# A change to a kernel

A Trainium2 kernel in Tile. Each change is traced through the code before it is run; then its result is given, and at the end why.

## The inputs

From the reference program:

~~~python
D_MODEL = 1024
BATCH = 1
SEQ = 256
DEPTH = 1
POOL_WINDOWS = (2, 4, 8, 16)
POOL_GROUPS = 4
POOL_GC = 64
POOL_W = POOL_GROUPS * POOL_GC
M_HEADS = 4
M_DH = 64
M_W = M_HEADS * M_DH
M_CONV = 4
M_CHUNK = 128
A_HEADS = 8
A_DH = 64
A_W = A_HEADS * A_DH
MOBA_BLOCK = 256
MOBA_TOPK = 3
Q_BLOCK = 128
MIX_W = POOL_W + M_W + A_W
OFF_MQK = POOL_W
OFF_MV = OFF_MQK + 2 * M_W
OFF_MO = OFF_MV + M_W
OFF_MI = OFF_MO + M_W
OFF_MF = OFF_MI + M_HEADS
OFF_A = OFF_MF + M_HEADS
IN_W = OFF_A + 3 * A_W
D_FF = 2816
FFN_CONV = 3
EPS = 1e-6
DEPTH_2 = 2
N_MIXERS = 3
REL_BUCKETS = 32
REL_EXACT = REL_BUCKETS // 2
REL_MAX_DIST = 128
ATTN_HEADS = 16
HEAD_DIM = D_MODEL // ATTN_HEADS
NSA_KV_HEADS = 4
NSA_QPG = ATTN_HEADS // NSA_KV_HEADS
CMP_STRIDE = 16
CMP_LEN = 2 * CMP_STRIDE
CMP_HIDDEN = 2 * HEAD_DIM
SEL_BLOCK = 64
SEL_COUNT = 16
NSA_WINDOW = 512
NSA_QBLOCK = 64
NSA_IN = ATTN_HEADS * HEAD_DIM + 6 * NSA_KV_HEADS * HEAD_DIM + 3 * ATTN_HEADS
HGRN_HEADS = 8
HGRN_CHUNK = 64
def setup_inputs(seed=0):
    out = dict(first_inputs(seed))
    for name, value in second_inputs(seed + 1).items():
        if name != "x":
            out[name + "_2"] = value
    return out
def setup_inputs(seed=0):
    import zlib
    import numpy as np
    out = dict(_drawn_inputs(seed))
    spreads = {}
    factors = {'ln1_g': 3.637,
     'm_b_i': 64.0,
     'm_norm_g': 8.0,
     'a_q_g': 8.0,
     'a_k_g': 8.0,
     'ln2_g': 4.077,
     'nsa_cmp_pos_2': 3.972,
     'hgrn_norm_gain_2': 25.229,
     'hgrn_lb_2': 3.053}
    for name, (base, spread) in spreads.items():
        noise = np.random.default_rng([zlib.crc32(name.encode()), seed]).standard_normal(out[name].shape)
        drawn = base * np.exp(spread * noise) if base else spread * noise
        out[name] = __import__('jax').numpy.asarray(drawn.astype(out[name].dtype))
    for name, factor in factors.items():
        out[name] = (out[name] * factor).astype(out[name].dtype)
    return out
~~~

## The kernel

This version passes the check below. Parts that the changes do not touch are left out, as marked.

~~~python
import math
import numpy as np
import concourse.bass as bass
import concourse.tile as tile
from concourse import mybir
F32 = mybir.dt.float32
F32R = mybir.dt.float32r
U32 = mybir.dt.uint32
AF = mybir.ActivationFunctionType
ALU = mybir.AluOpType
AX = mybir.AxisListType
PSUM = bass.MemoryType.PSUM
P = 128
S = 256
D = 1024
DFF = 2816
NEG = -1e30
ALPHA = 4.0 ** 0.25
PRI = 200
NH = 3
def _bucket(dist):
    n = np.maximum(dist, 0)
    nf = np.maximum(n, 1).astype(np.float64)
    large = 16 + np.floor(np.log(nf / 16.0) / math.log(8.0) * 16.0 + 1e-9).astype(np.int64)
    return np.where(n < 16, n, np.minimum(large, 31))
_CONST = {}
def _add(name, a):
    a = np.asarray(a, np.float32)
    full = np.zeros((P, int(np.prod(a.shape[1:]))), np.float32)
    full[: a.shape[0]] = a.reshape(a.shape[0], -1)
    _CONST[name] = full
def _make_constants():
    i = np.arange(P)
    _add("ident", np.eye(P))
    _add("mask1", np.concatenate([np.zeros((P, P)), np.where(i[None, :] <= i[:, None], 0.0, NEG)], axis=1))
    _add("cmaskT", np.where(i[:, None] <= i[None, :], 0.0, NEG))
# ... lines 37 to 58 left out
_COFF = {}
_CARR = []
# ... lines 61 to 65 left out
    _CARR.append(np.concatenate([_CONST[n] for n in _names], axis=1))
def kern(tc, A, out, upto=99, dbg=None):
    nc = tc.nc
    from contextlib import ExitStack
    ctx = ExitStack()
    with ctx:
        _kern(ctx, tc, nc, A, out, upto, dbg)
def _kern(ctx, tc, nc, A, out, upto, dbg):
    V, ACT, PE, POOL = nc.vector, nc.scalar, nc.tensor, nc.gpsimd
    cp = ctx.enter_context(tc.tile_pool(name="cp", bufs=1))
    wp = ctx.enter_context(tc.tile_pool(name="wp", bufs=4))
    xp = ctx.enter_context(tc.tile_pool(name="xp", bufs=2))
    pp = ctx.enter_context(tc.tile_pool(name="pp", bufs=4, space=PSUM))
    _n = [0]
    def nm(s):
        _n[0] += 1
        return f"{s}_{_n[0]}"
    def new_x(rms=False):
        t = xp.tile([P, D + 1], F32, tag="x", bufs=3, name=nm("x"))
        if rms:
            POOL.memset(t[:, D : D + 1], 32.0 * 1e-6 ** 0.5)
        return t
    x0 = []
    def load_x(tt):
        x0.append(new_x(True))
        nc.sync.dma_start(x0[tt][:, :D], A["x"][tt * P : (tt + 1) * P, :])
    load_x(0)
    cst = {0: cp.tile([P, P], F32, name="ident")}
    nc.sync.dma_start(cst[0], A["consts0"])
    def load_consts(i, pool, **kw):
        cst[i] = pool.tile([P, _CARR[i].shape[1]], F32, name=nm("cst"), **kw)
        nc.sync.dma_start(cst[i], A[f"consts{i}"])
    def C(name, rows=P):
        i, o, w = _COFF[name]
        return cst[i][:rows, o : o + w]
    units, held_units = [], set()
    def unit(kind, ap, shape):
        units.append((kind, ap, shape))
    def a_units(w, c0, n, kind="A"):
        for j in range(n):
            unit(kind, w[:, c0 + 256 * j : c0 + 256 * j + 256].rearrange("(k p) c -> p k c", p=P), [8, 256])
    def b_units(w, js):
        for j in js:
            unit("D", w[256 * j : 256 * j + 256, :].rearrange("(k p) c -> p k c", p=P), [2, 1024])
    def narrow(w, c0, n):
        unit("n", w[:, c0 : c0 + n].rearrange("(k p) c -> p k c", p=P), [8, n])
    def ffn_units(wg, cg, wu, cu, wd, nh=NH):
        for j in range(11):
            a_units(wg, cg + 256 * j, 1, "A" if j else "B")
            a_units(wu, cu + 256 * j, 1, "A" if j else "B")
            if j:
                if j > 11 - nh:
                    held_units.add(len(units))
                b_units(wd, [j - 1])
        held_units.add(len(units))
        b_units(wd, [10])
    pool_halves = set()
    def on_pool(a, step=1):
        pool_halves.update(range(2 * a, 2 * len(units), step))
    W = A["w_in"]
# ... lines 126 to 135 left out
    for li in range(2):
        ffn_units(A["ffn1_w_gate_2"][li], 0, A["ffn1_w_up_2"][li], 0, A["ffn1_w_down_2"][li])
        if li == 0:
            W = A["nsa_w_in_2"]
# ... lines 140 to 150 left out
        else:
            W = A["hgrn_w_in_2"]
# ... lines 153 to 159 left out
    PF, SP = 3, 5
    nxt = [0]
    hold = [None, 0]
    def load(i):
        if i >= len(units) or i in raws:
            return
        kind, ap, shape = units[i]
        t = wp.tile([P] + shape, F32, tag="raw", bufs=3, name=nm("raw"))
        if kind == "c":
            for lh in range(2):
                nc.sync.dma_start(t[64 * lh : 64 * lh + 64],
                                  A["nsa_cmp_w1_2"][ap, lh * 16 : lh * 16 + 16].rearrange("l d e -> d l e"))
        elif i < 2:
            for c in range(2):
                nc.sync.dma_start(t[:, 4 * c : 4 * c + 4], ap[:, 4 * c : 4 * c + 4])
        else:
            nc.sync.dma_start(t, ap)
        raws[i] = t
    def do_split(j):
# ... lines 179 to 183 left out
        raw = raws[i]
# ... lines 185 to 192 left out
        if kind == "n":
            w = wp.tile([P, h, 2, shape[1]], F32R, tag="hi", bufs=6, name=nm("hi"))
# ... lines 195 to 198 left out
        hi = pool.tile([P] + shape, F32R, tag="hi", bufs=b, name=nm("hi"))
        lo = pool.tile([P] + shape, F32R, tag=f"lo{c}", bufs=b // 2, name=nm("lo"))
# ... lines 201 to 203 left out
    def get():
        j = nxt[0]
        nxt[0] += 1
        for i in range(j // 2, j // 2 + PF + 1):
            load(i)
        for n in range(j, j + SP + 1):
            do_split(n)
        r = halves[j]
        halves[j] = None
        return r
    ident = C("ident")
    vecs = {}
    def load_vecs(parts):
        r0 = 0
        st = xp.tile([P, P], F32, tag="vst", bufs=1, name=nm("vst"))
# ... lines 219 to 223 left out
        ps = pp.tile([P, 512], F32, tag="acc1", bufs=2, name=nm("vps"))
        PE.transpose(ps[:, :P], st, ident)
        vt = cp.tile([P, n], F32, name=nm("vec"))
        V.tensor_copy(vt, ps[:, :n])
        r0 = 0
        for name, a in parts:
            vecs[name] = vt[:, r0 : r0 + a.shape[0]]
            r0 += a.shape[0]
    def all_vecs():
        load_vecs(
            [
                ("pool_scale", A["pool_scale"].rearrange("o (c p) -> (o c) p", p=P)),
                ("m_conv", A["m_conv"].rearrange("j (c p) -> (j c) p", p=P)),
                ("aqg", A["a_q_g2"]),
                ("akg", A["a_k_g2"]),
                ("lb", A["hgrn_lb_2"].rearrange("i (c p) -> (i c) p", p=P)),
            ]
        )
        for j in range(3):
            load_vecs([(f"ffn_conv{j}", A["ffn_conv"][j : j + 1].rearrange("o (c p) -> (o c) p", p=P))])
    def row_bc(ap, n, tag, bufs=1, pool=None):
        t = (pool or xp).tile([P, n], F32, tag=tag, bufs=bufs, name=nm("bc"))
        nc.sync.dma_start(t, ap.partition_broadcast(P))
        return t
    def psa():
        return pp.tile([P, 512], F32, tag="a", bufs=2, name=nm("psa"))
    def psb():
        return pp.tile([P, 512], F32, tag="b", bufs=2, name=nm("psb"))
    def psS(n="psS"):
        return pp.tile([P, 512], F32, tag="acc0", bufs=2, name=nm(n))
    def psT(n="psT"):
        return pp.tile([P, 512], F32, tag="acc1", bufs=2, name=nm(n))
    def v4(ps):
        return ps.rearrange("p (t s c) -> p t s c", t=2, s=2)
    def run(g):
        while True:
            try:
                next(g)
            except StopIteration as e:
                return e.value
    def drive(bulk, chains, n):
        for _ in bulk:
            for c in chains:
                for _ in range(n):
                    next(c, None)
    def end(*chains):
        chains = list(chains)
        while chains:
            chains = [c for c in chains if next(c, chains) is not chains]
    def gA(XT, alloc=None):
        r = []
        for c in range(2):
            hi, lo = get()
            ps = (alloc or psa)()
            r.append(ps)
            for k in range(8):
                PE.matmul(ps, hi[:, k, :], XT[:, k].rearrange("p t s c -> p (t s c)"), start=(k == 0), stop=False)
                PE.matmul(v4(ps)[:, :, 1, :], lo[:, k, :], XT[:, k, :, 0, :], start=False, stop=(k == 7))
            yield
        return r
    def mmA(XT, alloc=None):
        return run(gA(XT, alloc))
    def mmB_first(XT):
        ws, banks = [], [psa(), psa()]
        r = [[b[:, 256 * n : 256 * n + 256] for b in banks] for n in range(2)]
        for tt in range(2):
            for n in range(4):
                if tt == 0:
                    ws.append(get())
                hi, lo = ws[n]
                o = r[n // 2][tt]
                for k in range(4):
                    K = 4 * (n % 2) + k
                    PE.matmul(o, XT[:, K, tt, 0, :], hi[:, k, :], start=(K == 0), stop=False)
                    PE.matmul(o, XT[:, K, tt, 0, :], lo[:, k, :], start=False, stop=False)
                for k in range(4):
                    K = 4 * (n % 2) + k
                    PE.matmul(o, XT[:, K, tt, 1, :], hi[:, k, :], start=False, stop=(K == 7))
        return r
    def evA(pool, ps, scale=None, tag="z", bufs=None, out=None):
        z = out if out is not None else pool.tile([P, 2, 256], F32, tag=tag, name=nm("z"), **({} if bufs is None else {"bufs": bufs}))
        for c in range(2):
            s = pool.tile([P, 2, P], F32, tag="evs", bufs=2, name=nm("evs"))
            p4 = v4(ps[c])
            zc = z[:, c].rearrange("p (t c) -> p t c", t=2)
            if scale is None:
                ACT.activation(s, p4[:, :, 1, :], AF.Copy)
                V.tensor_tensor(zc, p4[:, :, 0, :], s, ALU.add)
            else:
                ACT.activation(s, p4[:, :, 1, :], AF.Copy, scale=scale)
                V.scalar_tensor_tensor(zc, p4[:, :, 0, :], scale, s, ALU.mult, ALU.add)
        return z
    def gB(XT):
        r = [psa(), psa()]
        for kh in range(2):
            hi, lo = get()
            n = hi.shape[2]
            for tt in range(2):
                for k in range(4):
                    K = 4 * kh + k
                    o = r[tt][:, :n]
                    PE.matmul(o, XT[:, K, tt, 0, :], hi[:, k, :], start=(K == 0), stop=False)
                    PE.matmul(o, XT[:, K, tt, 0, :], lo[:, k, :], start=False, stop=False)
                    PE.matmul(o, XT[:, K, tt, 1, :], hi[:, k, :], start=False, stop=(K == 7))
            yield
        return r
    def mmN(XT, n, pool, tag, bufs=1):
        pr = psa()
        for kh in range(2):
            w, _ = get()
            for k in range(4):
                K = 4 * kh + k
                PE.matmul(pr[: 2 * n], w[:, k].rearrange("p s c -> p (s c)"), XT[:, K].rearrange("p t s c -> p (t s c)"),
                          start=(K == 0), stop=(K == 7))
        r = pool.tile([2 * n, 2, 2, P], F32, tag=tag, bufs=bufs, name=nm("nr"))
        ACT.activation(r, v4(pr[: 2 * n]), AF.Copy)
        ps = psa()
        for tt in range(2):
            for s in range(2):
                PE.matmul(ps[:, n * tt : n * tt + n], r[:, tt, s, :], C(f"two{n}", 2 * n), start=(s == 0), stop=(s == 1))
        return ps[:, : 2 * n].rearrange("p (t c) -> p t c", t=2)
    def mmD(acc, H, k, w, tts, first, last, hfs=(0, 1)):
        hi, lo = w
        for tt in tts:
            for hf in hfs:
                cs = slice(hf * 512, (hf + 1) * 512)
                o = acc[tt][hf]
                PE.matmul(o, H[:, k, tt, 0, :], hi[:, 0, cs], start=first, stop=False)
                PE.matmul(o, H[:, k, tt, 0, :], lo[:, 0, cs], start=False, stop=False)
                PE.matmul(o, H[:, k, tt, 1, :], hi[:, 0, cs], start=False, stop=last)
    def new_acc(tt):
        return [(psS, psT)[tt]("acc") for _ in range(2)]
    def newXT():
        return xp.tile([P, 8, 2, 2, P], F32R, tag="XT", bufs=2, name=nm("XT"))
    def split_to(hi, lo, src):
        ACT.activation(hi, src, AF.Copy)
        V.tensor_tensor(lo, src, hi.bitcast(F32), ALU.subtract)
    def split_T(XT, k, z):
        split_to(XT[:, k, :, 0, :], XT[:, k, :, 1, :], z.rearrange("p (t c) -> p t c", t=2))
    def to_XT(XT, tt, x, k0=0, nk=8):
        for q in range(0, nk, 4):
            w = min(4, nk - q)
            ps = psb()
            for j in range(w):
                PE.transpose(ps[:, j * P : (j + 1) * P], x[:, (q + j) * P : (q + j + 1) * P], ident)
            ks = slice(k0 + q, k0 + q + w)
            split_to(XT[:, ks, tt, 0, :], XT[:, ks, tt, 1, :], ps[:, : w * P].rearrange("p (a b) -> p a b", a=w))
    mhalf = cp.tile([P, 16], F32, name="mhalf")
    V.memset(mhalf, -0.5)
    ACT.activation(cp.tile([P, 1], F32, name="warm"), mhalf[:, 0:1], AF.Square)
    def rsqrt(src, n, eps):
        r = xp.tile([P, 16], F32, tag="rsr", bufs=4, name=nm("rsr"))
        if eps:
            v = xp.tile([P, 16], F32, tag="rsv", bufs=4, name=nm("rsv"))
            POOL.tensor_scalar(v[:, :n], src, float(eps), None, ALU.add)
            src = v[:, :n]
        POOL.tensor_tensor(r[:, :n], src, mhalf[:, :n], ALU.pow)
        return r[:, :n]
    def rms_tile(tt, x, g, XT):
        ss = xp.tile([P, 1], F32, tag="ss", bufs=4, name=nm("ss"))
        y = xp.tile([P, D + 1], F32, tag="r", bufs=2, name=nm("r"))
        ACT.activation(y, x, AF.Square, scale=1.0 / 32, accum_out=ss)
        rs = rsqrt(ss, 1, 0)
        for hf in range(2):
            cs = slice(hf * 512, (hf + 1) * 512)
            V.scalar_tensor_tensor(y[:, cs], x[:, cs], rs, g[:, cs], ALU.mult, ALU.mult)
        to_XT(XT, tt, y[:, :D])
    def load_gb(g, b):
        t = xp.tile([P, 2, D], F32, tag="gb", bufs=1, name=nm("gb"))
        nc.sync.dma_start(t[:, 0, :], g.partition_broadcast(P))
        if b is not None:
            nc.sync.dma_start(t[:, 1, :], b.partition_broadcast(P))
        return t
    def ln_tile(tt, x, acc, gb, XT, final=False):
        y = new_x()
        r = xp.tile([P, D + 1], F32, tag="r", bufs=2, name=nm("r"))
        st = xp.tile([P, 4], F32, tag="st", bufs=4, name=nm("st"))
        for hf in range(2):
            cs = slice(hf * 512, (hf + 1) * 512)
            V.scalar_tensor_tensor(r[:, cs], x[:, cs], ALPHA, acc[hf], ALU.mult, ALU.add, accum_out=st[:, hf : hf + 1])
        V.tensor_scalar(st[:, 2:3], st[:, 0:1], st[:, 1:2], 1.0 / (32 * D), ALU.add, ALU.mult)
        V.tensor_scalar(r[:, D : D + 1], st[:, 2:3], 32.0, 32.0 * 1e-5 ** 0.5, ALU.mult, ALU.add)
        V.tensor_scalar(st[:, 3:4], st[:, 2:3], 32.0, None, ALU.mult)
        jk = xp.tile([P, D + 1], mybir.dt.bfloat16, tag="jk", bufs=1, name=nm("jk"))
        var = xp.tile([P, 1], F32, tag="ss", bufs=4, name=nm("var"))
        ACT.activation(jk, r, AF.Square, bias=st[:, 2:3], scale=-1.0 / 32, accum_out=var)
        rs = rsqrt(var, 1, 0)
        for hf in range(2):
            cs = slice(hf * 512, (hf + 1) * 512)
            V.scalar_tensor_tensor(y[:, cs], r[:, cs], st[:, 3:4], gb[:, 0, cs], ALU.subtract, ALU.mult)
        for hf in range(2):
            cs = slice(hf * 512, (hf + 1) * 512)
            V.scalar_tensor_tensor(y[:, cs], y[:, cs], rs, gb[:, 1, cs], ALU.mult, ALU.add)
        if final:
            nc.sync.dma_start(out[tt * P : (tt + 1) * P, :], y[:, :D])
        else:
            to_XT(XT, tt, y)
        return y
    def add_tile(tt, x, acc):
        y = new_x(True)
        for hf in range(2):
            cs = slice(hf * 512, (hf + 1) * 512)
            V.tensor_tensor(y[:, cs], acc[hf], x[:, cs], ALU.add)
        return y
    def ffn(XT, conv, half, finish):
        with tc.tile_pool(name=nm("ff"), bufs=2) as fp:
            nh = 2 if conv else NH
            hold[:] = fp, 2 * nh
            pend, held = None, []
            def conv_z(z, c0):
                y = fp.tile([P, 2, 256], F32, tag="cy", bufs=2, name=nm("cy"))
                for c in range(2):
                    w = [vecs[f"ffn_conv{j}"][:, c0 + c : c0 + c + 1] for j in range(3)]
                    V.tensor_scalar(y[:, c], z[:, c], w[2], None, ALU.mult)
                    V.scalar_tensor_tensor(y[:, c, 1:], z[:, c, :-1], w[1], y[:, c, 1:], ALU.mult, ALU.add)
                    V.scalar_tensor_tensor(y[:, c, 2:], z[:, c, :-2], w[0], y[:, c, 2:], ALU.mult, ALU.add)
                return y
            def z_of(pool, ps, c0):
                return conv_z(evA(pool, ps, tag="cz", bufs=2), c0) if conv else evA(pool, ps)
            def turn(src):
                pt = psa()
                for tt in range(2):
                    for c in range(2):
                        PE.transpose(pt[:, 256 * c + 128 * tt : 256 * c + 128 * tt + 128], src[:, tt, c * P : (c + 1) * P], ident)
                return pt.rearrange("p (c t) -> p c t", c=2)
            def times(h, a, b):
                if half:
                    V.scalar_tensor_tensor(h, a, 0.5, b, ALU.mult, ALU.mult)
                else:
                    V.tensor_tensor(h, a, b, ALU.mult)
            for j in range(11):
                sg = fp.tile([P, 2, 256], F32, tag="sg", name=nm("sg"))
# ... lines 456 to 458 left out
                if j == 0 and conv:
                    zs = []
                    for n, ps in enumerate((pg, pu)):
                        zt = fp.tile([P, 2, 256], F32, tag="cz", bufs=2, name=nm("zt"))
                        for tt in range(2):
                            ACT.activation(zt[:, tt], ps[tt][:, 0:256], AF.Copy)
                        zs.append(conv_z(turn(zt), 22 * n))
                    ACT.activation(sg, zs[0], AF.Silu)
                    times(h, sg, zs[1])
                elif j == 0:
# ... lines 469 to 471 left out
                    h = turn(sg)
                else:
                    zg = z_of(fp, mmA(XT), 2 * j)
                    ACT.activation(sg, zg, AF.Silu)
                    times(h, sg, z_of(fp, mmA(XT, psb), 22 + 2 * j))
                H = fp.tile([P, 2, 2, 2, P], F32R, tag="H", bufs=3, name=nm("H"))
                split_to(H[:, :, :, 0, :], H[:, :, :, 1, :], h.rearrange("p c (t x) -> p c t x", t=2))
                if j == 1:
                    acc = [new_acc(0), new_acc(1)]
                if j:
                    for c in range(2):
                        if j <= 11 - nh:
                            mmD(acc, pend, c, get(), (0, 1), j == 1 and c == 0, False)
                        else:
                            held.append((pend, c, get()))
                pend = H
            held += [(pend, c, get()) for c in range(2)]
            for tt in range(2):
                for hfs in ((0,), (1,)) if tt else ((0, 1),):
                    for n, (h, c, w) in enumerate(held):
                        mmD(acc, h, c, w, (tt,), False, n == len(held) - 1, hfs)
                finish(tt, acc[tt])
    def first_mix(XT, MT, W):
        with tc.tile_pool(name="m1", bufs=1) as mp:
            d = {}
            def sm(n="sm"):
                return mp.tile([P, 2, 4], F32, tag=nm("sm"), name=nm(n))
            def qk_m():
                pv, po = mmB_first(XT)
                d["va"] = va = mp.tile([P, 2, 4, 65], F32, name="va")
                POOL.memset(va, 1.0)
                d["so"] = so = mp.tile([P, 2, 256], F32, name="so")
# ... lines 504 to 510 left out
                for u in range(2):
                    z = evA(mp, (yield from gA(XT)), tag="t2", bufs=4)
                    y = mp.tile([P, 2, 256], F32, tag="t2", bufs=4, name=nm("my"))
# ... lines 514 to 518 left out
                    q = mp.tile([P, 2, 256], F32, tag=f"mT{u}", name=nm("mT"))
                    ACT.activation(q, y, AF.Silu)
                    if u == 1:
                        V.tensor_scalar(q, q, 0.125, None, ALU.mult)
                    mT.append(q)
                d["qT"], d["kT"] = mT
            def bulk_m():
                d["gt"] = gt = mp.tile([P, 2, 8], F32, name="gt")
                bif = row_bc(A["m_bif"], 8, "bif", pool=mp)
                V.tensor_tensor(gt, mmN(XT, 8, mp, "t2", 4), bif[:, None, :].broadcast_to([P, 2, 8]), ALU.add)
                yield
            def bulk_p():
                ps = yield from gA(XT)
                d["zp"] = zp = mp.tile([P, 2, 272], F32, tag="zp", name="zp")
                POOL.memset(zp[:, :, 0:16], 0.0)
                evA(mp, ps, out=zp[:, :, 16:272])
            def bulk_a(u):
                d["zq", u] = zq = evA(mp, (yield from gA(XT)), tag="zq", bufs=2)
                sq = mp.tile([P, 2, 256], F32, tag="t2", bufs=4, name=nm("asq"))
# ... lines 538 to 544 left out
                ss = mp.tile([P, 2, 8], F32, tag="ass", bufs=2, name=nm("ass"))
                V.tensor_copy(ss[:, 0, :], pq[:, 0:8])
                kn = mp.tile([P, 2, 4, 64], F32, tag="kn", bufs=1, name=nm("kn"))
                ks = mp.tile([P, 2, 4, 64], F32, tag="ks", bufs=1, name=nm("ks"))
# ... lines 549 to 555 left out
                d["rq", u] = rq = mp.tile([P, 8], F32, tag="rq", bufs=2, name=nm("rq"))
                V.tensor_scalar(rq, rs[:, 0:8], 0.125, None, ALU.mult)
                d["kn", u] = kn = mp.tile([P, 8, 64], F32, tag="kn", bufs=1, name=nm("kn"))
                V.tensor_tensor(kn, ks.rearrange("p t h d -> p (t h) d"), rs[:, 8:16, None].broadcast_to([P, 8, 64]), ALU.mult)
                d["vv", u] = vv = mp.tile([P, 2, 256], F32, tag="vv", bufs=2, name=nm("vv"))
                for tt in range(2):
                    ACT.activation(vv[:, tt], pv[tt][:, 0:256], AF.Copy)
            def mlstm():
# ... lines 564 to 586 left out
                er = mp.tile([4, 4, P], F32, tag="t2", bufs=4, name="er")
                V.tensor_copy(er, pr[0:4, :].rearrange("p (a b) -> p a b", a=4))
                yield
                mr = mp.tile([4, 2, P], F32, name="mr")
                rr = mp.tile([4, 4, P], F32, name="rr")
                for tt in range(2):
                    V.tensor_tensor_scan(mr[:, tt, :], er[:, tt, :], er[:, tt, :], -3e38, ALU.max, ALU.max)
                m1 = mp.tile([4, 1], F32, name="m1c")
# ... lines 595 to 603 left out
                rc = mp.tile([P, 4, 4], F32, name="rcol")
# ... lines 605 to 610 left out
                DT = mp.tile([P, 4, 2, P], F32, name="DT")
# ... lines 612 to 631 left out
                wk = mp.tile([P, 4], F32, name="wk")
# ... lines 633 to 638 left out
                kw = mp.tile([P, 4, 64], F32, name="kw")
# ... lines 640 to 646 left out
                cs_ = mp.tile([P, 2, 130], F32, name="cst1")
                V.tensor_copy(cs_, pcs[:, 0:260].rearrange("p (a b) -> p a b", a=2))
                yield
                aa = mp.tile([P, 4], F32, name="aa")
# ... lines 651 to 655 left out
                nd = mp.tile([P, 2, 4, 65], F32, name="nd")
# ... lines 657 to 675 left out
                dm = mp.tile([P, 8], F32, name="dm")
# ... lines 677 to 679 left out
                hc = mp.tile([P, 8, 64], F32, name="hc")
                V.tensor_tensor(hc, n8[:, :, 0:64], dm[:, :, None].broadcast_to([P, 8, 64]), ALU.mult)
                yield
                sq = mp.tile([P, 8, 64], F32, tag="t2", bufs=4, name="hsq")
                ACT.activation(sq, hc, AF.Square, scale=0.125)
                ss = mp.tile([P, 8], F32, tag="hss", bufs=2, name=nm("hss"))
# ... lines 686 to 693 left out
            def pooling():
                zp, rcc = d["zp"], C("rc").rearrange("p (a b) -> p a b", a=2)
                s2, s4 = [mp.tile([P, 2, 272], F32, tag="L", bufs=2, name=nm("sw")) for _ in range(2)]
                s8 = mp.tile([P, 272], F32, tag="LT", bufs=2, name="s8")
                dd = mp.tile([P, 2, 256], F32, tag="t2", bufs=4, name="dd")
# ... lines 699 to 710 left out
                po = mp.tile([P, 2, 256], F32, tag="t2", bufs=4, name="po")
# ... lines 712 to 717 left out
            def att(u):
                zq, kn, rq, vv = [d[n, u] for n in ("zq", "kn", "rq", "vv")]
                kT2 = mp.tile([P, 2, 256], F32, tag="kT2", bufs=2, name=nm("kT2"))
# ... lines 721 to 727 left out
                oo = mp.tile([P, 2, 4, 64], F32, tag="oo", bufs=1, name=nm("oo"))
                Ls, lls = [], []
                def scores(hp):
                    L = mp.tile([P, 2, 384], F32, tag="L", bufs=2, name=nm("L"))
                    mx = mp.tile([P, 2, 2], F32, tag="mx", bufs=2, name=nm("mx"))
                    ll = mp.tile([P, 2, 2], F32, tag="ll", bufs=2, name=nm("ll"))
                    Ls.append(L)
                    lls.append(ll)
                    for i in range(2):
# ... lines 737 to 745 left out
                        nb = mp.tile([P, 2], F32, tag="nb", bufs=2, name=nm("nb"))
# ... lines 747 to 753 left out
                def values(hp):
                    L, ll = Ls[hp], lls[hp]
                    V.reciprocal(ll, ll)
                    LT = mp.tile([P, 2, 384], F32, tag="LT", bufs=2, name=nm("LT"))
# ... lines 758 to 785 left out
            wpl = mp.tile([P, 2, P], F32, name="wpl")
# ... lines 787 to 791 left out
            gqk = mp.tile([P, 1], F32, name="gqk")
# ... lines 793 to 795 left out
            M = mlstm()
# ... lines 797 to 807 left out
    def nsa_mix(XT, MT, W):
        with tc.tile_pool(name="m2", bufs=1) as mp:
            d, biases = {}, {}
            load_consts(3, mp, tag="E", bufs=3)
            def load_bias(i):
                if i < 8:
                    b = mp.tile([P, 2, 384], F32, tag="bias", bufs=3, name=nm("bias"))
                    nc.sync.dma_start(b, toep[2 * i : 2 * i + 2].rearrange("h p j -> p h j"))
                    biases[i] = b
            for i in range(3):
                load_bias(i)
            pos = mp.tile([P, 2, 32], F32, name="posT")
            pst = mp.tile([64, 64], F32, tag="pcx", bufs=1, name="pst")
            nc.sync.dma_start(pst, A["nsa_cmp_pos_2"])
            w2 = mp.tile([P, 2, 2, 64], F32, tag="E", bufs=3, name="cw2")
# ... lines 823 to 825 left out
            def blocks():
# ... lines 827 to 835 left out
                for kv in range(2):
                    z = evA(mp, (yield from gA(XT)), tag="zq", bufs=2)
                    blk = mp.tile([P, 16, 2, 2, 15], F32, tag="QS", bufs=2, name=nm("blk"))
# ... lines 839 to 845 left out
            def hidden(kv):
                ph = psS()
                for l in range(16):
                    if l % 8 == 0:
                        w1, _ = get()
                    PE.matmul(ph[:, 0:60], w1[:, l % 8, :], d["blk"][kv][:, l].rearrange("p c r n -> p (c r n)"),
                              start=(l == 0), stop=(l == 15))
                d["hid", kv] = hid = mp.tile([P, 4, 16], F32, tag=f"hid{kv}", name=nm("hid"))
                V.memset(hid, 0.0)
                ACT.activation(hid[:, :, 0:15], ph[:, 0:60].rearrange("p (g n) -> p g n", g=4), AF.Gelu_apprx_tanh)
            kc = mp.tile([P, 4, 2, 16], F32, name="kc")
            vblk = mp.tile([P, 4, 4, 64], F32, name="vblk")
            def compressed():
# ... lines 859 to 866 left out
                hrep = mp.tile([P, 4, 4, 32], F32, tag="T", bufs=2, name="hrep")
# ... lines 868 to 879 left out
            KH = mp.tile([P, 4, 2, 256], F32R, name="KH")
            KL = mp.tile([P, 4, 2, 256], F32R, name="KL")
            def keys(br):
                z = evA(mp, (yield from gA(XT)), tag="zq", bufs=2)
                for r in range(2):
                    rs = slice(64 * r, 64 * r + 64)
                    for o in (r, 1 - r):
                        ACT.activation(KH[64 * o : 64 * o + 64, r::2, br, :], z[rs], AF.Copy)
                        V.tensor_tensor(KL[64 * o : 64 * o + 64, r::2, br, :], z[rs], KH[rs, r::2, br, :].bitcast(F32), ALU.subtract)
            vv = [mp.tile([P, 2, 256], F32, name=f"v{br}") for br in range(2)]
            gate = mp.tile([P, 2, 16, 3], F32, name="gate")
            gc = mp.tile([P, 2, 16], F32, name="gc")
            def gates():
                ACT.activation(gate, mmN(XT, 48, mp, "wo").rearrange("p t (h b) -> p t h b", b=3), AF.Sigmoid)
                V.tensor_scalar(gc[:, 1, :], gate[:, 0, :, 0], C("cvalid"), None, ALU.mult)
                V.tensor_copy(gc[:, 0, :], gate[:, 1, :, 0])
                yield
            def bulk_q(u):
                d["zq", u] = evA(mp, (yield from gA(XT)), scale=0.125, tag="zq", bufs=2)
            def group(u):
                zq = d["zq", u]
                QS = mp.tile([P, 2, 2, 256], F32R, tag="QS", bufs=2, name=nm("QS"))
# ... lines 902 to 906 left out
                oo = mp.tile([P, 2, 4, 64], F32, tag="oo", bufs=1, name=nm("oo"))
                Es, lls, pos_ = {}, {}, {}
                def logits():
# ... lines 910 to 915 left out
                    d["lc"] = lc = mp.tile([P, 8, 15], F32, tag="lc", bufs=1, name=nm("lc"))
                    d["mc"] = mc = mp.tile([P, 8], F32, tag="mc", bufs=2, name=nm("mc"))
# ... lines 918 to 926 left out
                def weights():
# ... lines 928 to 932 left out
                    pcx = mp.tile([P, 2, 4, 32], F32, tag="pcx", bufs=1, name=nm("pcx"))
# ... lines 934 to 939 left out
                    d["pcT"] = pcT = mp.tile([P, 2, P], F32, tag="pcT", bufs=1, name=nm("pcT"))
                    ACT.activation(pcT, pt[:, 0:256].rearrange("p (a b) -> p a b", a=2), AF.Copy)
                def first():
                    pc = psb().rearrange("p (t c) -> p t c", t=2)
                    for tt in range(2):
                        PE.matmul(pc[:, tt, 0:256], d["pcT"][:, tt, :], vblk[:, u].rearrange("p a b -> p (a b)"), start=True, stop=True)
                    ACT.activation(oo, pc.rearrange("p t (h d) -> p t h d", d=64), AF.Copy)
                def scores(j):
                    if j % 2 == 0:
                        lls[j // 2] = mp.tile([P, 2, 2, 2], F32, tag="ll", bufs=4, name=nm("ll"))
# ... lines 950 to 955 left out
                    E = mp.tile([P, 768], F32, tag="E", bufs=3, name=nm("E"))
                    E0 = E[:, 0:256].rearrange("p (b s) -> p b s", b=2)
                    E1 = E[:, 256:768].rearrange("p (b s) -> p b s", b=2)
                    mx = mp.tile([P, 4], F32, tag="mx", bufs=4, name=nm("mx"))
# ... lines 960 to 974 left out
                def turned(j):
# ... lines 976 to 983 left out
                    T = mp.tile([P, 6, P], F32, tag="T", bufs=2, name=nm("T"))
# ... lines 985 to 987 left out
                def values(j):
# ... lines 989 to 999 left out
                    if j % 2 == 1:
# ... lines 1001 to 1003 left out
                        w = mp.tile([P, 2, 2, 2, 64], F32, tag="wo", bufs=1, name=nm("wo"))
# ... lines 1005 to 1042 left out
    def hgrn_mix(XT, MT, W):
        with tc.tile_pool(name="m3", bufs=1) as mp:
            load_consts(4, mp)
            lbv = vecs["lb"].rearrange("p (i h) -> p i h", i=2)
            lm = mp.tile([P, 8], F32, name="lm")
            e = mp.tile([P, 2, 8], F32, name="lbe")
# ... lines 1049 to 1054 left out
            lb = mp.tile([P, 8], F32, name="lb")
            V.tensor_tensor(lb, e[:, 0], e[:, 1], ALU.add)
            V.tensor_tensor(lb, lb, e[:, 0], ALU.subtract)
            om = mp.tile([P, 8], F32, name="om")
# ... lines 1059 to 1061 left out
            for n in range(2):
                t = mp.tile([P, 2, 2, P], F32, name=f"AT{n}")
# ... lines 1064 to 1067 left out
            def gv(pg, pv):
                gz = mp.tile([P, 2, 2, P], F32, tag="gz", bufs=2, name=nm("gz"))
                vv = mp.tile([P, 2, 256], F32, tag="vv", bufs=2, name=nm("vv"))
                for tt in range(2):
                    g = pg[tt][:, 0:256].rearrange("p (c d) -> p c d", c=2)
                    ACT.activation(gz[:, tt], g, AF.Sigmoid)
                    V.tensor_tensor(gz[:, tt], gz[:, tt], g, ALU.mult)
                    ACT.activation(vv[:, tt], pv[tt][:, 0:256], AF.Copy)
                g3 = gz.rearrange("p t c d -> p (t c) d")
                POOL.tensor_tensor(g3, g3, hg[:, None, :].broadcast_to([P, 4, P]), ALU.mult)
                return gz, vv
            def bulk(u):
# ... lines 1080 to 1083 left out
                ff = mp.tile([P, 2, 256], F32, tag="ff", bufs=2, name=nm("ff"))
                kk = mp.tile([P, 2, 256], F32, tag="kk", bufs=2, name=nm("kk"))
# ... lines 1086 to 1092 left out
                qq = mp.tile([P, 2, 256], F32, tag="qq", bufs=2, name=nm("qq"))
# ... lines 1094 to 1099 left out
            def heads(u):
                ff, kk, qq, gz, vv = d[u]
                AT = ATs[u % 2]
# ... lines 1103 to 1107 left out
                qe = mp.tile([P, 2, 256], F32, tag="qe", bufs=2, name=nm("qe"))
# ... lines 1109 to 1113 left out
                for n, m in enumerate((1, 2, 4, 8, 16, 32, 64)):
# ... lines 1115 to 1126 left out
                    nt = mp.tile([P, 2, 2 * nb], F32, tag=f"tot{m}", bufs=1, name=nm("tot"))
# ... lines 1128 to 1137 left out
                A1 = mp.tile([P, 2, P], F32, tag="A1", bufs=2, name=nm("A1"))
# ... lines 1139 to 1146 left out
                ss = mp.tile([P, 4], F32, tag="oss", bufs=2, name=nm("oss"))
                jk = mp.tile([P, P], F32, tag="jk", bufs=1, name=nm("jk"))
# ... lines 1149 to 1153 left out
                oo = mp.tile([P, 2, 256], F32, tag="oo", bufs=2, name=nm("oo"))
                for tt in range(2):
                    for c in range(2):
                        V.scalar_tensor_tensor(oo[:, tt, c * P : (c + 1) * P], po[:, tt, c * P : (c + 1) * P],
                                               rs[:, 2 * tt + c : 2 * tt + c + 1], gz[:, tt, c, :], ALU.mult, ALU.mult)
                    to_XT(MT, tt, oo[:, tt], 2 * u, 2)
                    yield
            run(bulk(0))
            prev = []
            for u in range(4):
                g = heads(u)
                if u < 3:
                    drive(bulk(u + 1), prev + [g], 2)
                    end(*prev, g)
                else:
                    drive(W.early(), [g], 1)
                    end(g)
    class Out:
        def __init__(self, MT):
            self.MT = MT
        def early(self):
            self.acc = [[psa(), psa()], None]
            ws = []
            for n in range(6):
                ws.append(get())
                mmD(self.acc, self.MT, n, ws[n], (0,), n == 0, False)
                yield
            self.acc[1] = [psS("acc"), psS("acc")]
            for n in range(6):
                mmD(self.acc, self.MT, n, ws[n], (1,), n == 0, False)
                yield
        def last(self, finish):
            ws = [get(), get()]
            for tt in range(2):
                for hf in range(2):
                    for n in range(2):
                        mmD(self.acc, self.MT, 6 + n, ws[n], (tt,), False, n == 1, (hf,))
                finish(tt, self.acc[tt])
    g1 = load_gb(A["ln1_g"], None)
# ... lines 1193 to 1195 left out
    XT = newXT()
    for tt in range(2):
# ... lines 1198 to 1203 left out
    def load_bias_consts(mp):
        cst[1] = mp.tile([P, 768], F32, tag="LT", bufs=2, name="cst1")
        POOL.dma_start(cst[1][0:33, 0:512], A["consts1"][0:33])
        rb = mp.tile([33, 16], F32, name="rb")
        V.memset(rb, 1.0)
        POOL.dma_start(rb[0:32], A["rel_bias_2"])
        return rb
    def relative_bias(mp, rb):
        prv = psT()
        PE.matmul(prv[0:16], rb, C("oh", 33), start=True, stop=True)
        rv = mp.tile([P, 768], F32, tag="L", bufs=2, name="rv")
        V.tensor_copy(rv[0:16, 0:512], prv[0:16])
        POOL.dma_start(scr, rv[0:16, 0:512])
    def bias_tiles():
        sa = scr[:, :]
        i = POOL.dma_start(toep, bass.AP(tensor=sa.tensor, offset=sa.offset + 127, ap=[[512, 16], [-1, P], [1, 384]]))
        tc.keep_in_program_order(i)
    x = list(x0)
    def done(n):
        if upto == n:
            for tt in range(2):
                nc.sync.dma_start(out[tt * P : (tt + 1) * P, :], x[tt][:, :D])
        return upto == n
    MT = newXT()
    W = Out(MT)
    first_mix(XT, MT, W)
    if dbg is not None and upto == 0:
        t = xp.tile([P, 8, 512], F32, name="dbgt")
# ... lines 1232 to 1234 left out
    XT = newXT()
    XTn = [XT]
    def fin_a(tt, acc):
        with tc.high_priority(offset=PRI):
            x[tt] = add_tile(tt, x[tt], acc)
            rms_tile(tt, x[tt], g2[:, 0, :], XTn[0])
    W.last(fin_a)
    if done(1):
        return
    bias_tiles()
    XTn = [newXT()]
    def fin_b(tt, acc):
        with tc.high_priority(offset=PRI):
            x[tt] = add_tile(tt, x[tt], acc)
            to_XT(XTn[0], tt, x[tt])
    ffn(XT, True, False, fin_b)
    if done(2):
        return
    n = 3
    for li in range(2):
        gb = load_gb(A["ln_gain_2"][li, 0:1], A["ln_bias_2"][li, 0:1])
        XT, XTn = XTn[0], [newXT()]
        def fin(tt, acc):
            with tc.high_priority(offset=PRI):
                x[tt] = ln_tile(tt, x[tt], acc, gb, XTn[0])
        ffn(XT, False, True, fin)
        if done(n):
            return
        n += 1
        gb = load_gb(A["ln_gain_2"][li, 1:2], A["ln_bias_2"][li, 1:2])
        XT, MT = XTn[0], newXT()
        W = Out(MT)
        (nsa_mix if li == 0 else hgrn_mix)(XT, MT, W)
        XTn = [newXT()]
        W.last(fin)
        if done(n):
            return
        n += 1
        gb = load_gb(A["ln_gain_2"][li, 2:3], A["ln_bias_2"][li, 2:3])
        XT, XTn = XTn[0], [newXT() if li == 0 else None]
        if li == 1:
            def fin(tt, acc):
                with tc.high_priority(offset=PRI):
                    ln_tile(tt, x[tt], acc, gb, None, final=True)
        ffn(XT, False, True, fin)
        if done(n):
            return
        n += 1
_OUT = ((256, 1024), "float32")
# ... lines 1284 to 1303 left out
def kernel(**inputs):
    import concourse.bacc as _bacc
    from concourse.bass_utils import run_bass_kernel_spmd as _run
    nc = _bacc.Bacc("TRN2", target_bir_lowering=False, num_devices=1)
    arrays, args = {}, {}
    for name, a in _layout(inputs).items():
        arrays[f"in_{name}_dram"] = a
        args[name] = nc.dram_tensor(f"in_{name}_dram", a.shape, mybir.dt.from_np(a.dtype), kind="ExternalInput").ap()
    out = nc.dram_tensor("out_0_dram", _OUT[0], mybir.dt.from_np(np.dtype(_OUT[1])), kind="ExternalOutput").ap()
# ... lines 1313 to 1317 left out
~~~

## The check

Each version is built for the chip and then run in the instruction-level simulator with its race detector on. The run must end, and the outputs must be finite and agree with the reference within bounds. A version can fail by a data race, a semaphore race, a deadlock, NaN or inf, wrong values, a read of memory that it has not written, or a refusal by the build. The simulator fills memory that was never written with NaN and refuses most reads of bytes that still belong to an earlier tile. Tile gives a tile its slot at its first write; tiles of one tag take their slots in the order in which the code first writes them, while other ready work may be reordered; a deadlock over slots is found when the kernel is built.

## Change 1, to the kernel above

~~~diff
--- before.py
+++ after.py
@@ -18,6 +18,7 @@
 ALPHA = 4.0 ** 0.25
 PRI = 200
 NH = 3
+LNNS = (4900, 4500)
 def _bucket(dist):
     n = np.maximum(dist, 0)
     nf = np.maximum(n, 1).astype(np.float64)
@@ -253,6 +254,18 @@
         return pp.tile([P, 512], F32, tag="acc0", bufs=2, name=nm(n))
     def psT(n="psT"):
         return pp.tile([P, 512], F32, tag="acc1", bufs=2, name=nm(n))
+    later = []
+    def behind(ns, ins):
+        later.append([ns, ins])
+    def bulk_mm(o, l, r, start, stop, ns=107):
+        i = PE.matmul(o, l, r, start=start, stop=stop)
+        for e in list(later):
+            e[0] -= ns
+            if e[0] <= 0:
+                later.remove(e)
+                for t in e[1]:
+                    tc.add_manual_dep(t.ins, i.ins.name,
+                                      mybir.DependencyInfo(mybir.DependencyClass.NoSync, mybir.DependencyReason.DATA))
     def v4(ps):
         return ps.rearrange("p (t s c) -> p t s c", t=2, s=2)
     def run(g):
@@ -277,8 +290,8 @@
             ps = (alloc or psa)()
             r.append(ps)
             for k in range(8):
-                PE.matmul(ps, hi[:, k, :], XT[:, k].rearrange("p t s c -> p (t s c)"), start=(k == 0), stop=False)
-                PE.matmul(v4(ps)[:, :, 1, :], lo[:, k, :], XT[:, k, :, 0, :], start=False, stop=(k == 7))
+                bulk_mm(ps, hi[:, k, :], XT[:, k].rearrange("p t s c -> p (t s c)"), k == 0, False, 213)
+                bulk_mm(v4(ps)[:, :, 1, :], lo[:, k, :], XT[:, k, :, 0, :], False, k == 7)
             yield
         return r
     def mmA(XT, alloc=None):
@@ -294,11 +307,11 @@
                 o = r[n // 2][tt]
                 for k in range(4):
                     K = 4 * (n % 2) + k
-                    PE.matmul(o, XT[:, K, tt, 0, :], hi[:, k, :], start=(K == 0), stop=False)
-                    PE.matmul(o, XT[:, K, tt, 0, :], lo[:, k, :], start=False, stop=False)
+                    bulk_mm(o, XT[:, K, tt, 0, :], hi[:, k, :], K == 0, False)
+                    bulk_mm(o, XT[:, K, tt, 0, :], lo[:, k, :], False, False)
                 for k in range(4):
                     K = 4 * (n % 2) + k
-                    PE.matmul(o, XT[:, K, tt, 1, :], hi[:, k, :], start=False, stop=(K == 7))
+                    bulk_mm(o, XT[:, K, tt, 1, :], hi[:, k, :], False, K == 7)
         return r
     def evA(pool, ps, scale=None, tag="z", bufs=None, out=None):
         z = out if out is not None else pool.tile([P, 2, 256], F32, tag=tag, name=nm("z"), **({} if bufs is None else {"bufs": bufs}))
@@ -322,9 +335,9 @@
                 for k in range(4):
                     K = 4 * kh + k
                     o = r[tt][:, :n]
-                    PE.matmul(o, XT[:, K, tt, 0, :], hi[:, k, :], start=(K == 0), stop=False)
-                    PE.matmul(o, XT[:, K, tt, 0, :], lo[:, k, :], start=False, stop=False)
-                    PE.matmul(o, XT[:, K, tt, 1, :], hi[:, k, :], start=False, stop=(K == 7))
+                    bulk_mm(o, XT[:, K, tt, 0, :], hi[:, k, :], K == 0, False)
+                    bulk_mm(o, XT[:, K, tt, 0, :], lo[:, k, :], False, False)
+                    bulk_mm(o, XT[:, K, tt, 1, :], hi[:, k, :], False, K == 7)
             yield
         return r
     def mmN(XT, n, pool, tag, bufs=1):
@@ -348,9 +361,9 @@
             for hf in hfs:
                 cs = slice(hf * 512, (hf + 1) * 512)
                 o = acc[tt][hf]
-                PE.matmul(o, H[:, k, tt, 0, :], hi[:, 0, cs], start=first, stop=False)
-                PE.matmul(o, H[:, k, tt, 0, :], lo[:, 0, cs], start=False, stop=False)
-                PE.matmul(o, H[:, k, tt, 1, :], hi[:, 0, cs], start=False, stop=last)
+                bulk_mm(o, H[:, k, tt, 0, :], hi[:, 0, cs], first, False, 213)
+                bulk_mm(o, H[:, k, tt, 0, :], lo[:, 0, cs], False, False, 213)
+                bulk_mm(o, H[:, k, tt, 1, :], hi[:, 0, cs], False, last, 213)
     def new_acc(tt):
         return [(psS, psT)[tt]("acc") for _ in range(2)]
     def newXT():
@@ -360,12 +373,13 @@
         V.tensor_tensor(lo, src, hi.bitcast(F32), ALU.subtract)
     def split_T(XT, k, z):
         split_to(XT[:, k, :, 0, :], XT[:, k, :, 1, :], z.rearrange("p (t c) -> p t c", t=2))
-    def to_XT(XT, tt, x, k0=0, nk=8):
+    def to_XT(XT, tt, x, k0=0, nk=8, ns=0):
         for q in range(0, nk, 4):
             w = min(4, nk - q)
             ps = psb()
-            for j in range(w):
-                PE.transpose(ps[:, j * P : (j + 1) * P], x[:, (q + j) * P : (q + j + 1) * P], ident)
+            ts = [PE.transpose(ps[:, j * P : (j + 1) * P], x[:, (q + j) * P : (q + j + 1) * P], ident) for j in range(w)]
+            if ns:
+                behind(ns + 150 * q, ts)
             ks = slice(k0 + q, k0 + q + w)
             split_to(XT[:, ks, tt, 0, :], XT[:, ks, tt, 1, :], ps[:, : w * P].rearrange("p (a b) -> p a b", a=w))
     mhalf = cp.tile([P, 16], F32, name="mhalf")
@@ -417,7 +431,7 @@
         if final:
             nc.sync.dma_start(out[tt * P : (tt + 1) * P, :], y[:, :D])
         else:
-            to_XT(XT, tt, y)
+            to_XT(XT, tt, y, ns=LNNS[tt])
         return y
     def add_tile(tt, x, acc):
         y = new_x(True)
~~~

### Trace

1. The diff in its order.
   - `LNNS = (4900, 4500)`: a constant, in nanoseconds, indexed by `tt`.
   - `later`, `behind`, `bulk_mm`: a Python list of pending entries. `bulk_mm` issues one matmul, subtracts its cost from every entry, and at zero or below adds a NoSync edge between saved instructions and that matmul.
   - `gA`: 16 matmuls per half, costs 213 and 107; banks of tag "a", or of `alloc`.
   - `mmB_first`: 12 matmuls per (tt, n) at 107; tag "a".
   - `gB`: 107 each; tag "a".
   - `mmD`: 213 each; the accumulators.
   - `to_XT`: the transposes are kept in `ts`; if `ns` is nonzero, an entry of `ns + 150 * q` is pushed. Tag "b".
   - `ln_tile`: passes `ns=LNNS[tt]`. No tile, shape or semaphore is added.

2. Do the rewritten matmuls keep their operands and flags? In `gA`, `start=(k == 0), stop=False` became `k == 0, False, 213`, and the second became `False, k == 7`. In `mmB_first` and `gB` the triples are `K == 0, False`, then `False, False`, then `False, K == 7`. In `mmD` they are `first, False`, `False, False`, `False, last`. `bulk_mm(o, l, r, start, stop, ns=107)` passes them by keyword in the same roles. `has_written` behaviour is therefore unaltered, and this closes.

3. Does the comprehension in `to_XT` alter the transposes? Same output slices, same inputs, same `ident`, for `j in range(w)`; `split_to` still follows in the trace. Calls without `ns` (`fin_b`, `rms_tile`, `heads`) push nothing. Closed.

4. Which way does the edge point? The call is `tc.add_manual_dep(t.ins, i.ins.name, ...)`, with the transpose first and the later matmul's name second. In the signature, the first argument is the instruction the edge runs from and the second the one it runs to. `issue_after(ins)` describes its edges as going to `ins` from each instruction that must queue behind it. By that convention the transpose is the one that waits and the matmul must issue first, which agrees with the name `behind`. Each edge thus holds an earlier-traced transpose until a later-traced matmul has issued. That is legal only if the matmul does not itself need that transpose.

5. End of a plain FFN, tt = 0: is there enough independent work? `nh = NH = 3`. With `j <= 11 - nh`, j = 1..8 goes straight to `mmD`; j = 9 and 10 append two each, and two more follow, so `held` has 6 entries. After `finish(0, ...)`, tt = 1 runs hfs (0,) and (1,): 2 × 6 × 3 = 36 matmuls at 213, which is 7668 ns.
   - Entry q = 0: 4900. After 23 matmuls 4899 is spent; the 24th fires it.
   - Entry q = 4: 4900 + 600 = 5500. After 25 it is 5325; the 26th (5538) fires it.
   Those matmuls read `H` and down weights and write `acc[1]`. None reads `XTn[0]`, so both edges close without a cycle here.

6. tt = 1 after an FFN: entries of 4500 and 5100. They are paid by whatever bulk matmuls are traced next. If that is `mmB_first`, the first pass, tt = 0, has 4 × 12 = 48 matmuls at 107, 5136 ns in total. 43 × 107 = 4601 fires the first, and 48 × 107 = 5136 the second, while 47 × 107 = 5029 does not. The 48th is the last one reading only `XT[:, K, 0, ...]`, so both would fit exactly. Whether the mixers open with `mmB_first` sits in left-out lines (`blocks`, `nsa_mix`, `bulk`), and is left undecided.

7. `ln_tile` is also called from `W.last(fin)` after `nsa_mix`, since `fin` there calls it. How much work follows tt = 0 there? `last` takes `ws = [get(), get()]`. Per tt: 2 values of hf × 2 values of n, each `mmD(..., (tt,), False, n == 1, (hf,))` with 3 matmuls, so 12 matmuls.
   - tt = 0: 12 matmuls, then `finish(0, ...)` pushes 4900 and 5500.
   - tt = 1: 12 × 213 = 2556. The entries fall to 2344 and 2944. Neither fires.
   - `finish(1, ...)` pushes 4500 and 5100.
   Four entries are pending when `last` returns.

8. What do the next bulk matmuls read? After `W.last(fin)` and `done(n)`, the code does `XT, XTn = XTn[0], [...]` and `ffn(XT, False, True, fin)`. That `XT` is the very tile whose tt = 0 half the pending transposes feed through `split_to`. `load_gb` and `done` trace no matmul (and `upto` is 99).
   Lines 456 to 458 in `ffn` are left out, but the matmuls and transposes printed there (`mmA(XT)`, `mmA(XT, psb)`, `turn`, then `mmD` on `H` made from their results) descend from `XT`. No independent bulk matmul is available in the body.

9. The case with `mmB_first(XT)`, the most favourable one since it reads tt = 0 alone first. Matmul 1 reads `XT[:, 0, 0, 0, :]`, written by `split_to` from the q = 0 transposes of tt = 0. The remaining 2344 is spent by 22 × 107 = 2354, so the q = 0 transposes get an edge behind matmul 22. Matmul 22 is n = 1, the second of the four final ones: it reads `XT[:, 5, 0, 1, :]` and writes `r[0][0]`, the region opened by matmul 1 with `start`.
   - Transposes q = 0 wait for matmul 22.
   - Matmul 22 accumulates onto the same `o` as matmul 1 and is ordered after it.
   - Matmul 1 waits for `split_to`, which waits for transposes q = 0.
   That is a closed cycle. The q = 4 entry, 2944, fires at 28 × 107 = 2996, in n = 2, which reads K = 0 of tt = 0. It needs q = 0, which is stuck.

10. Could another opening escape? With `gA` instead, matmul 1 reads `XT[:, 0]` over both halves, and the later matmul that meets zero writes a bank or consumes data behind the same XT. 2344 at 213 and 107 is reached inside the first half, on the same `ps`. Again a cycle. So the left-out lines do not decide it.

11. Could priority or NoSync soften it? `tc.high_priority(offset=PRI)` only ranks ready instructions, and a transpose with an unmet edge is not ready. NoSync drops the semaphore, but the edge still binds the order in which Tile schedules the two. The scheduler would be left with nothing ready on that chain.

12. Remaining places: with li = 1, `W.last(fin)` after `hgrn_mix` repeats the counts of step 7 and the same cycle. The final FFN's `ln_tile` has `final=True` and pushes nothing. Memory contents, PSUM banks and tags gain no fault.

13. Weighing: the operands and flags are intact; the FFN-end delays for tt = 0 fit (36 matmuls). The fault is in the out-projection end, where only 2556 ns of independent work stands behind a 4900 ns delay, so the edge lands on a matmul that needs the delayed transposes. It holds on every schedule and should be met when the schedule is built. The residual doubt is the direction of the edge, read from the convention in step 4. A deadlock is the forecast.

Verdict before the run: it deadlocks (chance of passing: 8 in 100).

### Result

The version deadlocked.

~~~text
DeadlockException: Deadlock detected!
Tile hi_1290_6669 (needed by I-6671, InstActivation from kernel.py::202) is waiting for a slot of tag 'hi' of pool 'wp' (bufs=6); all of that tag's slots are held by hi_1244_6440, hi_1250_6463, hi_1253_6485, hi_1261_6547, hi_1263_6551, hi_1288_6653.
Tile raw_1310_6832 (needed by I-6833, InstDMACopy from kernel.py::177) is waiting for a slot of tag 'raw' of pool 'wp' (bufs=3); all of that tag's slots are held by raw_1287_6651, raw_1292_6685, raw_1300_6780.
Tile gb_1594_8300 (needed by I-8301, InstDMACopy from kernel.py::407) is waiting for a slot of tag 'gb' of pool 'xp' (bufs=1); all of that tag's slots are held by gb_1281_6641.
If the tiles on a line above must be live at the same time, raise bufs= for their tag or give some of them another tag.
  line 1327, in kernel: with tile.TileContext(nc) as tc:
~~~

## Trying a fix

Steps 7 to 9 found it: 2556 ns stand behind the 4900 ns delay. Names gb_1281 through raw_1287 fit the FFN opening after `nsa_mix`; hi_1244 stays held because that opening's matmuls cannot run, so hi_1290, raw_1310 and gb_1594 wait. Delays must fit `W.last`.

~~~diff
--- before.py
+++ after.py
@@ -20,4 +20,5 @@
 NH = 3
 LNNS = (4900, 4500)
+MIXNS = (1900, 4500)
 def _bucket(dist):
     n = np.maximum(dist, 0)
@@ -409,5 +410,5 @@
             nc.sync.dma_start(t[:, 1, :], b.partition_broadcast(P))
         return t
-    def ln_tile(tt, x, acc, gb, XT, final=False):
+    def ln_tile(tt, x, acc, gb, XT, final=False, ns=0):
         y = new_x()
         r = xp.tile([P, D + 1], F32, tag="r", bufs=2, name=nm("r"))
@@ -432,5 +433,5 @@
             nc.sync.dma_start(out[tt * P : (tt + 1) * P, :], y[:, :D])
         else:
-            to_XT(XT, tt, y, ns=LNNS[tt])
+            to_XT(XT, tt, y, ns=ns)
         return y
     def add_tile(tt, x, acc):
@@ -1269,7 +1270,7 @@
         gb = load_gb(A["ln_gain_2"][li, 0:1], A["ln_bias_2"][li, 0:1])
         XT, XTn = XTn[0], [newXT()]
-        def fin(tt, acc):
+        def fin(tt, acc, ns=LNNS):
             with tc.high_priority(offset=PRI):
-                x[tt] = ln_tile(tt, x[tt], acc, gb, XTn[0])
+                x[tt] = ln_tile(tt, x[tt], acc, gb, XTn[0], ns=ns[tt])
         ffn(XT, False, True, fin)
         if done(n):
@@ -1281,5 +1282,5 @@
         (nsa_mix if li == 0 else hgrn_mix)(XT, MT, W)
         XTn = [newXT()]
-        W.last(fin)
+        W.last(lambda tt, acc: fin(tt, acc, MIXNS))
         if done(n):
             return
~~~

After tt = 0 in `W.last`, 1900 fires at matmul 9 (1917) and 2500 at matmul 12 (2556), all independent. For tt = 1, 4500 and 5100 fire at matmuls 43 and 48 of `mmB_first`, which likely opens each FFN: raw_1287, raw_1292 and raw_1300 match its name order. The main risk is the left-out opening of `hgrn_mix`: with `gB` or `gA` there, the FFN-end delay for tt = 1 would deadlock. A pass is likelier. Chance of passing: 80 in 100.

The patched version passed the check.

The pass confirms that 1900 and 4500 leave no cycle after `W.last`, and that the FFN-end delays fit every opening that follows, `hgrn_mix` included; the patched version was not run on a chip. The patch cures the fault and gives up 3000 of the 4900 for tt = 0 there. That `mmB_first` opens each FFN was a guess at left-out lines, marked likely; the opening of `hgrn_mix` was named as a risk, and that of `nsa_mix` is not printed either. The margins stay thin: 2500 against 2556, and, where `mmB_first` opens the next part, 5100 against 5136.

## Why change 1 failed

An edge made by `add_manual_dep(t.ins, i.ins.name, ...)`, which `bulk_mm` calls for the entries that `behind` adds, makes the transpose wait for the later matmul. It is legal only if that matmul does not depend on the transpose. After tt = 0 in `W.last` only 2556 ns of such work remains, and the printed FFN work that follows all descends from `XT`, so the delay of 4900 ends on a matmul that needs the transpose. Before the change no such edge existed: the transposes waited only on what Tile itself tracks.

On a chip. The build stops while the instructions are being ordered, so no program exists and nothing reaches a chip.

The trace in hindsight. The forecast was right and for the right cause. Step 7 decided it by its count; steps 8 and 9 closed the cycle. Step 9 is loose in one detail: matmul 28 itself reads K = 1 of tt = 0, the second K of n = 2, which comes from the q = 0 transposes all the same. The result settles the edge direction, which step 4 read from a convention and step 13 kept as its residual doubt: a deadlock fits a transpose waiting for the later matmul. The FFN-end delays of steps 5 and 6 remain in the patched version through the default `ns=LNNS` of `fin`, so they build, including into both mixers. Steps 9 and 10 rested on an assumed opening of `ffn` in left-out lines, but covered `mmB_first` and `gA`.

To carry over. When a manual edge delays an instruction behind a later matmul chosen by a running cost, add up at every call site the work traced before the first consumer of that instruction. If the delay exceeds that sum, check whether the chosen matmul depends on the delayed instruction.
